# A change to a kernel

A Trainium2 kernel in Tile. Each change is traced through the code before it is run; then its result is given, and at the end why.

## The inputs

From the reference program:

~~~python
D_MODEL = 1024
BATCH = 1
SEQ = 2048
DEPTH = 1
GRID_W = 64
CTX_LEN = 256
D_MIX = D_MODEL
EPS = 1e-6
A_GROUPS = 4
A_WIDTH = D_MIX // 2
A_GROUP_DIM = A_WIDTH // A_GROUPS
CHUNK_A = 128
ROWS_PER_CHUNK = CHUNK_A // GRID_W
B_HEADS = 4
B_WIDTH = D_MIX - A_WIDTH
B_DV = B_WIDTH // B_HEADS
B_DK = B_DV // 2
B_KEY_WIDTH = B_HEADS * B_DK
GATE_RANK = 16
GATE_TAU = 16.0
CHUNK_B = 64
N_GROUPS = 8
EXPERTS_PER_GROUP = 8
N_EXPERTS = N_GROUPS * EXPERTS_PER_GROUP
TOP_K = 2
D_EXPERT = D_MODEL // 2
MOE_BLOCK = 128
OFF_AU = 0
OFF_AV = OFF_AU + A_WIDTH
OFF_BQ = OFF_AV + A_WIDTH
OFF_BR = OFF_BQ + B_KEY_WIDTH
OFF_BK = OFF_BR + B_WIDTH
OFF_BV = OFF_BK + B_KEY_WIDTH
OFF_BG = OFF_BV + B_WIDTH
D_IN = OFF_BG + 2 * GATE_RANK
kernel_name = 'hymba_gmlp_gla_hmoe_dit'
_drawn_inputs = setup_inputs
def setup_inputs(seed: int = 0) -> dict:
    key = jax.random.key(seed)
    ks = jax.random.split(key, 32)
    L, D = DEPTH, D_MODEL
    nrm = lambda k, shape, s: jax.random.normal(k, shape, jnp.float32) * s
    return {
        'x': nrm(ks[0], (BATCH, SEQ, D), 1.0),
        'c': nrm(ks[1], (BATCH, D), 1.0),
        'ctx': nrm(ks[2], (BATCH, CTX_LEN, D), 1.0),
        'c_ctx': nrm(ks[3], (D,), 1.0),
        'w_mod': nrm(ks[4], (L, D, 6 * D), 0.5 * D ** -0.5),
        'b_mod': nrm(ks[5], (L, 6 * D), 0.01),
        'g_norm1': 1.0 + nrm(ks[6], (L, D), 0.01),
        'w_in': nrm(ks[7], (L, D, D_IN), D ** -0.5),
        'ln_v_g': 1.0 + nrm(ks[8], (L, A_WIDTH), 0.01),
        'ln_v_b': nrm(ks[9], (L, A_WIDTH), 0.01),
        'w_sp': nrm(ks[10], (L, A_GROUPS, CHUNK_A, CHUNK_A), CHUNK_A ** -0.5),
        'b_sp': 1.0 + nrm(ks[11], (L, A_GROUPS, CHUNK_A), 0.01),
        'w_gate_up': nrm(ks[12], (L, 2, GATE_RANK, B_KEY_WIDTH), GATE_RANK ** -0.5),
        'b_gate': nrm(ks[13], (L, 2, B_KEY_WIDTH), 0.01),
        'g_gla': 1.0 + nrm(ks[14], (L, B_WIDTH), 0.01),
        'w_out': nrm(ks[15], (L, D_MIX, D), D_MIX ** -0.5),
        'g_norm2': 1.0 + nrm(ks[16], (L, D), 0.01),
        'w_router_g': nrm(ks[17], (L, D, N_GROUPS), D ** -0.5),
        'b_router_g': nrm(ks[18], (L, N_GROUPS), 0.01),
        'w_router_e': nrm(ks[19], (L, D, N_EXPERTS), D ** -0.5),
        'b_router_e': nrm(ks[20], (L, N_EXPERTS), 0.01),
        'w1': nrm(ks[21], (L, N_EXPERTS, D, D_EXPERT), D ** -0.5),
        'w3': nrm(ks[22], (L, N_EXPERTS, D, D_EXPERT), D ** -0.5),
        'w2': nrm(ks[23], (L, N_EXPERTS, D_EXPERT, D), D_EXPERT ** -0.5),
        'g_final': 1.0 + nrm(ks[24], (D,), 0.01),
    }
def setup_inputs(seed=0):
    import zlib
    import numpy as np
    out = dict(_drawn_inputs(seed))
    spreads = {}
    factors = {'ctx': 6.405,
     'c_ctx': 8.0,
     'b_mod': 4.192,
     'g_norm1': 8.0,
     'ln_v_g': 8.0,
     'ln_v_b': 8.0,
     'b_sp': 8.0,
     'b_gate': 8.0,
     'g_gla': 8.0,
     'g_norm2': 8.0,
     'b_router_g': 8.0,
     'b_router_e': 25.258,
     'g_final': 31.505}
    for name, (base, spread) in spreads.items():
        noise = np.random.default_rng([zlib.crc32(name.encode()), seed]).standard_normal(out[name].shape)
        drawn = base * np.exp(spread * noise) if base else spread * noise
        out[name] = __import__('jax').numpy.asarray(drawn.astype(out[name].dtype))
    for name, factor in factors.items():
        out[name] = (out[name] * factor).astype(out[name].dtype)
    return out
~~~

## The kernel

This version passes the check below. Parts that the changes do not touch are left out, as marked.

~~~python
from contextlib import ExitStack
import concourse.bass as bass
import concourse.tile as tile
from concourse import mybir
from concourse._compat import with_exitstack
F32 = mybir.dt.float32
F32R = mybir.dt.float32r
BF = mybir.dt.bfloat16
I32 = mybir.dt.int32
U32 = mybir.dt.uint32
AF = mybir.ActivationFunctionType
OP = mybir.AluOpType
AX = mybir.AxisListType
P = 128
S, D, LC = 2048, 1024, 256
KD = D // P
NT, NCT = S // P, LC // P
NP, NCP = NT // 2, NCT // 2
H, DK, DV, CB = 4, 64, 128, 64
G, NE, EG, F = 8, 64, 8, 512
KF = F // P
EPS = 1e-6
RS_C = 2.0 ** -65.56
@with_exitstack
def kernel_body(ctx: ExitStack, tc: tile.TileContext, a: dict, out: bass.AP):
    nc = tc.nc
    vec, act, pool, pe, sp = nc.vector, nc.scalar, nc.gpsimd, nc.tensor, nc.sync
    ctx.enter_context(tc.manual_schedule())
    const = ctx.enter_context(tc.tile_pool(name="const", bufs=1))
    dram = ctx.enter_context(tc.tile_pool(name="dram", bufs=1, space=bass.MemoryType.DRAM))
    ps1 = ExitStack()
    psp = ps1.enter_context(tc.tile_pool(name="ps", bufs=1, space=bass.MemoryType.PSUM))
    wa = ctx.enter_context(tc.tile_pool(name="wa", bufs=14))
    wb = ctx.enter_context(tc.tile_pool(name="wb", bufs=16))
    p1s = ExitStack()
    p1k = p1s.enter_context(tc.tile_pool(name="p1k", bufs=1))
    p1x = p1s.enter_context(tc.tile_pool(name="p1x", bufs=4))
    NB = {"tp": 2, "mm": 4, "aux": 2}
    def pt(tag, shape, name):
        return psp.tile(list(shape), F32, name=name, tag=tag, bufs=NB[tag])
    def dt(name, shape):
        return dram.tile(list(shape), F32, name=name)
# ... lines 43 to 46 left out
    mxD = dt("mxD", [NT, P, KD, P])
# ... lines 48 to 51 left out
    def rsqrt(sm, dst, src, scale, n):
        x = sm.tile([P, n], F32, name="rs_x", tag=f"rs_x{n}", bufs=2)
        t = sm.tile([P, n], F32, name="rs_t", tag=f"rs_t{n}", bufs=2)
        vec.tensor_scalar(x, src, scale, EPS, op0=OP.mult, op1=OP.add)
        vec.tensor_scalar(t.bitcast(I32), x.bitcast(I32), 1, 0x7FFFFFFF,
                          op0=OP.logical_shift_right, op1=OP.bitwise_xor)
        vec.tensor_scalar(dst, t, RS_C, None, op0=OP.mult)
        for _ in range(3):
            vec.scalar_tensor_tensor(t, dst, -0.5, dst, op0=OP.mult, op1=OP.mult)
            vec.tensor_tensor(t, t, x, op=OP.mult)
            vec.scalar_tensor_tensor(dst, t, 1.5, dst, op0=OP.add, op1=OP.mult)
    def split_w(raw, hi, lo):
        act.activation(hi, raw, AF.Copy)
        vec.tensor_tensor(lo, raw, hi.bitcast(F32), op=OP.subtract)
    def mm3(o, lh, ll, wh, wl, start, stop):
        pe.matmul(o, lh, wh, start=start, stop=False)
        pe.matmul(o, lh, wl, start=False, stop=False)
        pe.matmul(o, ll, wh, start=False, stop=stop)
    def wraw(stg, src, n, per, cols, tag="x", bufs=2):
        out_ = []
        for k0 in range(0, n, per):
            m = min(per, n - k0)
            raw = stg.tile([P, m, cols], F32, name="raw", tag=tag, bufs=bufs)
            sp.dma_start(out=raw, in_=src[:, k0:k0 + m])
            out_.append(raw)
        return out_
    def wsplit1(raw, wp, hs, ls):
        m, cols = raw.shape[1], raw.shape[2]
        hi = wp.tile([P, m, cols], F32R, name="hi", tag="w")
        lo = wp.tile([P, m, cols], F32R, name="lo", tag="w")
        split_w(raw, hi, lo)
        hs += [hi[:, i] for i in range(m)]
        ls += [lo[:, i] for i in range(m)]
    def cload(name, shape, src=None, dt=F32, p=const):
        t = p.tile(list(shape), dt, name=name)
        sp.dma_start(out=t, in_=a[name] if src is None else src)
        return t
    es = ExitStack()
    wk = es.enter_context(tc.tile_pool(name="p1a", bufs=1))
    XT = {}
    def xload(pr):
        isc = pr < 0
        XT[pr] = []
        for t in range(2):
            x = wk.tile([P, D], F32, name="x", tag="x", bufs=2)
            r0 = (2 * (pr + NCP if isc else pr) + t) * P
            sp.dma_start(out=x, in_=(a["ctx"] if isc else a["x"])[r0:r0 + P])
            XT[pr].append(x)
    cs = cload("cs", [P, KD, 2])
    sig = const.tile([P, KD, 2], F32, name="sig")
    act.activation(sig, cs, AF.Silu)
    aT = const.tile([P, KD, 2], F32, name="aT")
    shT = const.tile([P, KD, 2], F32, name="shT")
    mrow = wa.tile([2, 2, 512], F32, name="mrow0", tag="w"), wa.tile([2, 2, 512], F32, name="mrow1", tag="w")
    bmod = wa.tile([2, D], F32, name="bmod0", tag="w"), wa.tile([2, D], F32, name="bmod1", tag="w")
    mtile = [wb.tile([P, D], F32, name="wt", tag="w") for _ in range(2 * KD)]
# ... lines 108 to 110 left out
        sp.dma_start(out=mtile[i], in_=a["w_modA"][i // KD, i % KD])
# ... lines 112 to 115 left out
    sp.dma_start(out=bmod[1], in_=a["b_mod"][:, D:2 * D].to_broadcast([2, D]))
# ... lines 117 to 120 left out
    trs = wk.tile([P, 4, P], F32R, name="trs")
# ... lines 122 to 124 left out
    wuw = wk.tile([98, H, 2, DK], F32, name="wuw", tag="la")
# ... lines 126 to 130 left out
        sp.dma_start(out=wuw[96:98, :, d, :],
                     in_=a["b_gate"][d:d + 1].rearrange("r (h k) -> r h k", h=H).to_broadcast([2, H, DK]))
    wuw = wuw.rearrange("r h d k -> r (h d k)")
    wup = wk.tile([98, 512], F32R, name="wup")
    wuh = wk.tile([98, 512], F32R, name="wuh", tag="lah")
    isb = wk.tile([98, 2], F32, name="isb")
# ... lines 137 to 140 left out
    dec = p1k.tile([P, 2 * (NT + NCT), H], F32, name="dec")
    qh, ql, rh, rl = [], [], [], []
    kgh, kgl, vh, vl, uh, ul, ah, al = ([] for _ in range(8))
    zgT = [wk.tile([98, P], F32R, name=f"zgT{i}") for i in range(2)]
    for z in zgT:
        vec.memset(z[96:98].bitcast(F32), 1.0)
    sf = [wk.tile([64, 512], F32, name=f"sf{i}") for i in range(2)]
    vec.memset(sf[0], 0.0)
    tt = wk.tile([P, 4, P], F32, name="tt")
    wsp = wk.tile([P, 4, P], F32, name="wsp")
    lng = wk.tile([P, 4], F32, name="lng")
    nsf = 0
    SSQ = {}
    def xsq(pr):
        ss = SSQ[pr] = wk.tile([P, 2], F32, name="ss", tag="ss")
        for t in range(2):
            sq = wk.tile([P, D], BF, name="sq", tag="ke")
            act.activation(sq, XT[pr][t], AF.Square, accum_out=ss[:, t:t + 1])
    def xnorm(pr):
        rs = wk.tile([P, 2], F32, name="rs", tag="rs")
        rsqrt(wk, rs, SSQ[pr], 1.0 / D, 2)
        for t in range(2):
            vec.tensor_scalar(XT[pr][t], XT[pr][t], rs[:, t:t + 1], None, op0=OP.mult)
    XH, XL = {}, {}
    def xhl_new(pr, g):
        for X, n in ((XH, "xh"), (XL, "xl")):
            if g == 0:
                X[pr] = []
            X[pr].append(p1x.tile([P, 2, 256], F32R, name=n, tag=n))
        return XH[pr][-1], XL[pr][-1]
    def xtr(pr, g):
# ... lines 172 to 178 left out
        xf = wk.tile([P, 2, 256], F32, name="xf", tag="xf", bufs=2)
# ... lines 180 to 184 left out
        vec.tensor_tensor(xl, xf, xh.bitcast(F32), op=OP.subtract)
        if not isc:
            pool.dma_start(out=xD[pr, :, 2 * g:2 * g + 2], in_=xf)
    LHL = {}
    KG, PV, KZ, VV, LA, PB, PR, KDt, KE = ({} for _ in range(9))
    def lhs(pr, t, k):
        ts = slice(t * P, (t + 1) * P)
        return XH[pr][k // 2][:, k % 2, ts], XL[pr][k // 2][:, k % 2, ts]
    def kv_mm(pr, t, k0, k1):
        ti = 2 * pr + t
# ... lines 195 to 201 left out
        if k1 == KD:
            kz = KZ[ti] = wk.tile([P, 352], F32, name="kz", tag="kz", bufs=2)
            act.activation(kz[:, 0:288], KG[ti], AF.Copy)
            zh = wk.tile([P, 32], F32R, name="zh", tag="zh")
# ... lines 206 to 208 left out
            VV[ti] = wk.tile([P, 512], F32, name="vv", tag="vv", bufs=2)
# ... lines 210 to 212 left out
    def zg_t(ti):
        pz = pt("tp", [96, P], "pz")
        pe.transpose(pz, KZ[ti][:, 256:352], ident)
        vec.tensor_copy(zgT[ti % 2][0:96], pz)
    def lg_mm(ti):
        lg = pt("aux", [P, 512], "lg")
        pe.matmul(lg, zgT[ti % 2], wup, start=True, stop=True)
        LA[ti] = wk.tile([P, 512], F32, name="la", tag="la")
        e1 = wk.tile([P, 512], F32, name="e1", tag="e1")
        act.activation(e1, lg, AF.Abs)
        act.activation(e1, e1, AF.Exp, scale=-1.0)
        act.activation(e1, e1, AF.Ln, bias=1.0)
        vec.scalar_tensor_tensor(LA[ti], lg, 0.0, e1, op0=OP.min, op1=OP.subtract)
        LHL[ti] = [wk.tile([P, 512], F32R, name=n, tag=n) for n in ("lah", "lal")]
        split_w(LA[ti], *LHL[ti])
    def pb_mm(ti):
# ... lines 229 to 232 left out
        def sums(ps, tri):
            for d in range(2):
                for i in range(2):
                    pe.matmul(ps[:, d], tri[d], lav[i][:, d], start=i == 0, stop=i == 1)
# ... lines 237 to 245 left out
        if not isc:
            en = wk.tile([P, 2, H, DK], F32, name="en", tag="e1")
            act.activation(en, pb, AF.Exp, scale=-1.0)
            KE[ti] = wk.tile([P, H, 2, DK], F32, name="ke", tag="ke")
            for d in range(2):
                vec.tensor_tensor(KE[ti][:, :, d], kk, en[:, d], op=OP.mult)
        er = wk.tile([P, 2, H, DK], F32, name="er", tag="er")
        act.activation(er, pr_, AF.Exp)
        KDt[ti] = wk.tile([P, H, 2, DK], F32, name="kd", tag="kd")
        for d in range(2):
            vec.tensor_tensor(KDt[ti][:, :, d], kk, er[:, d], op=OP.mult)
        if not isc:
            eb = wk.tile([P, 512], F32, name="eb", tag="lal")
# ... lines 259 to 261 left out
    def pk_tr(ti):
        pk = pt("tp", [P, 512], "pk")
        for h in range(H):
            pe.transpose(pk[:, h * P:(h + 1) * P], KE[ti][:, h].rearrange("p d k -> p (d k)"), ident)
        kt = wk.tile([P, 512], F32, name="kt", tag="er")
        vec.tensor_copy(kt, pk)
        pool.dma_start(out=kveD[ti, :, 0:512], in_=kt)
    def pkv_mm(ti):
        nonlocal nsf
        ci = 2 * (ti + NCT)
        for c in range(2):
# ... lines 273 to 282 left out
            kb = wk.tile([P, 512], F32, name="kb", tag="kb", bufs=2)
# ... lines 284 to 289 left out
    sc = [p1k.tile([P, 512], F32, name=f"sc{i}") for i in range(2)]
    pool.memset(sc[0][64:128], 0.0)
    nsb = 0
    def back(ci, tag="kbb"):
        nonlocal nsb
        s0, s1 = sc[nsb % len(sc)], sc[(nsb + 1) % len(sc)]
        nsb += 1
        kb = wk.tile([P, 512], F32, name="kbb", tag=tag, bufs=2)
        sp.dma_start(out=kb[64:128], in_=kvbD[ci])
        for h in range(H):
            hs = slice(h * P, (h + 1) * P)
            pool.tensor_scalar(s1[64:128, hs], s0[64:128, hs], dec[64:128, ci, h:h + 1], None, op0=OP.mult)
        pool.tensor_tensor(s1[64:128], s1[64:128], kb[64:128], op=OP.add)
    T = NT - 1
    PU, PAV, GU, GA = {}, {}, {}, {}
    def u_mm(pr, cp, i):
        if i == 0:
            PU[pr, cp] = pt("mm", [P, 2, 256], "pu")
        cs_ = slice((2 * cp + i) * P, (2 * cp + i + 1) * P)
        for k in range(KD):
            mm3(PU[pr, cp][:, i], uh[k][:, cs_], ul[k][:, cs_], XH[pr][k // 2][:, k % 2], XL[pr][k // 2][:, k % 2],
                k == 0, k == KD - 1)
    def u_gelu(pr, cp):
        GU[cp] = wk.tile([P, 2, 256], F32, name="gu", tag="gu", bufs=2)
        act.activation(GU[cp], PU[pr, cp], AF.Gelu_apprx_tanh)
    def av_mm(pr, t, k0, k1):
        if k0 == 0:
            PAV[t] = pt("mm", [P, 512], "pav")
        for k in range(k0, k1):
            lh, ll = lhs(pr, t, k)
            mm3(PAV[t], lh, ll, ah[k], al[k], k == 0, k == KD - 1)
    def av_ln(t):
        ga = GA[t] = wk.tile([P, 4, P], F32, name="ga", tag="ga", bufs=2)
        act.activation(ga, PAV[t], AF.Gelu_apprx_tanh)
        st = wk.tile([P, 4, 6], F32, name="st", tag="st")
        mv = wk.tile([P, 4, 2], F32, name="mv", tag="mv")
# ... lines 326 to 329 left out
        rs = wk.tile([P, 4], F32, name="rs4", tag="rs4")
# ... lines 331 to 333 left out
    def psx_mm(pr, t):
        ti, ga = 2 * pr + t, GA[t]
        ts = slice(t * P, (t + 1) * P)
        psx = pt("aux", [P, 4, P], "psx")
        for g in range(4):
            pe.matmul(psx[:, g], ga[:, g], wsp[:, g], start=True, stop=True)
        if ti < T:
            mf = wk.tile([P, 4, P], F32, name="mf", tag="mf")
        else:
            mf = wb.tile([P, 4, P], F32, name="mf", tag="w")
        for g in range(4):
            vec.scalar_tensor_tensor(mf[:, g], psx[:, g], lng[:, g:g + 1], tt[:, g], op0=OP.mult, op1=OP.add)
        for cp in range(2):
            vec.tensor_tensor(mf[:, 2 * cp:2 * cp + 2], mf[:, 2 * cp:2 * cp + 2], GU[cp][:, :, ts], op=OP.mult)
        (pool if ti < T else act).dma_start(out=mxD[ti, :, 0:4], in_=mf)
    act.preload_act_table_set("natural_log_exp_and_others")
    xsq(-1)
    pm = {}
    for half in range(2):
        for j in range(2):
            pm[j] = pt("mm", [P, 512], "pm")
        for k in range(KD):
            for j in range(2):
                pe.matmul(pm[j][0:2], sig[:, k], mtile[half * KD + k][:, j * 512:(j + 1) * 512],
                          start=k == 0, stop=k == KD - 1)
        for j in range(2):
            vec.tensor_tensor(mrow[half][:, j], pm[j][0:2], bmod[half][:, j * 512:(j + 1) * 512], op=OP.add)
        if half == 0:
            xnorm(-1)
            for i in range(2):
                wsplit1(raw_kg[i], wa, kgh, kgl)
    pmt = pt("aux", [P, 16, 2], "pmt")
    for c in range(16):
        pe.transpose(pmt[:, c], mrow[c // 8][:, (c // 4) % 2, (c % 4) * P:(c % 4 + 1) * P], ident[0:2, 0:2])
    wsplit1(raw_kg[2], wa, kgh, kgl)
    vec.tensor_copy(shT, pmt[:, 0:KD])
    vec.scalar_tensor_tensor(aT, pmt[:, KD:], 1.0, g1T[:, :, None].to_broadcast([P, KD, 2]), op0=OP.add, op1=OP.mult)
    for g in range(4):
        wsplit1(raw_v[g], wa, vh, vl)
        xtr(-1, g)
    pool.tensor_copy(wup[0:64], wuw[0:64])
    pool.tensor_copy(wuh, wuw)
    pool.tensor_tensor(wuw[64:98], wuw[64:98], wuh[64:98].bitcast(F32), op=OP.subtract)
    pool.tensor_scalar(wuw[64:98], wuw[64:98], isb[64:98, 1:2], None, op0=OP.mult)
    vec.scalar_tensor_tensor(wup[64:98], wuh[64:98].bitcast(F32), isb[64:98, 0:1], wuw[64:98], op0=OP.mult, op1=OP.add)
    xload(0)
    raw_ua = []
    def ua_load(i):
        src, k = (a["w_u"], i) if i < KD else (a["w_av"], i - KD)
        raw = wk.tile([P, 512], F32, name="raw", tag="gu" if i % 4 < 2 else "ga", bufs=2)
        sp.dma_start(out=raw, in_=src[:, k])
        raw_ua.append(raw)
    def ua_split(i):
        hs, ls = (uh, ul) if i < 4 else (ah, al)
        hi = wb.tile([P, 2, 512], F32R, name="hi", tag="w")
        lo = wb.tile([P, 2, 512], F32R, name="lo", tag="w")
        for j in range(2):
            split_w(raw_ua[2 * i + j], hi[:, j], lo[:, j])
            hs.append(hi[:, j])
            ls.append(lo[:, j])
    lnb = wk.tile([P, 512], F32, name="lnb", tag="er")
    bsp = wk.tile([1, 512], F32, name="bsp", tag="mf")
    sp.dma_start(out=wsp, in_=a["w_spT"])
    sp.dma_start(out=lng, in_=a["lngT"])
    sp.dma_start(out=lnb, in_=a["ln_v_b"].to_broadcast([P, 512]))
    sp.dma_start(out=bsp, in_=a["b_sp"])
# ... lines 400 to 411 left out
    kv_mm(-1, 1, 4, KD)
    ptt = pt("aux", [P, 4, P], "ptt")
    for g in range(4):
        pe.matmul(ptt[:, g], lnb[:, g * P:(g + 1) * P], wsp[:, g], start=True, stop=False)
# ... lines 416 to 430 left out
    for pr in range(NP):
# ... lines 432 to 434 left out
        if pr:
            psx_mm(pr - 1, 0)
        else:
            pkv_mm(-1)
        kv_mm(pr, 1, 0, 2)
# ... lines 440 to 446 left out
        if nx:
            xsq(pr + 1)
        else:
            raw_q = wraw(wk, a["w_q"], KD, 4, 256)
            raw_r = wraw(wk, a["w_r"], KD, 2, 512)
# ... lines 452 to 454 left out
        if nx:
            xnorm(pr + 1)
        else:
            for raw in raw_q:
                wsplit1(raw, wa, qh, ql)
        u_mm(pr, 0, 1)
        lg_mm(t1)
        u_mm(pr, 1, 0)
        pk_tr(t0)
        pkv_mm(t0)
        if not nx:
            for raw in raw_r[0:2]:
                wsplit1(raw, wa, rh, rl)
        u_mm(pr, 1, 1)
        pb_mm(t1)
        if not nx:
            for raw in raw_r[2:4]:
                wsplit1(raw, wa, rh, rl)
        u_gelu(pr, 0)
        u_gelu(pr, 1)
        if not nx:
            break
        for g in range(4):
# ... lines 478 to 498 left out
    QP, RP, KVE, SS = {}, {}, {}, {T: [None, None]}
    def c_s0(ti, c):
        SS[ti][c] = sc[nsb % len(sc)]
        sp.dma_start(out=SS[ti][c][0:64], in_=sD[2 * ti + c])
    def c_kv(ti):
        if ti == T:
            KVE[ti] = [wb.tile([P, 512], F32, name=f"kve{i}", tag="w") for i in range(3)]
        else:
            KVE[ti] = [wk.tile([P, 512], F32, name=f"kve{i}", tag=f"kve{i}", bufs=2) for i in range(3)]
        for i in (2, 0, 1):
            sp.dma_start(out=KVE[ti][i], in_=kveD[ti, :, i * 512:(i + 1) * 512])
    def q_mm(ti):
        QP[ti] = pt("mm", [P, 256], "pq")
        for k in range(KD):
            mm3(QP[ti], *lhs(ti // 2, ti % 2, k), qh[k], ql[k], k == 0, k == KD - 1)
    def r_mm(ti, k0, k1):
        if k0 == 0:
            RP[ti] = pt("mm", [P, 512], "prr")
        for k in range(k0, k1):
            mm3(RP[ti], *lhs(ti // 2, ti % 2, k), rh[k], rl[k], k == 0, k == KD - 1)
    q_mm(T)
    psx_mm(NP - 1, 0)
# ... lines 521 to 533 left out
    W, WT = {}, []
    NW, NR = 25, 28
    def wload(n):
        for m in range(len(W), min(n, len(seq))):
            if m < NR:
                WT.append((wa if m < 14 else wb if m < NW else wk).tile([P, D], F32, name=f"we{m}", tag="w" if m < NW else f"we{m}"))
            e, k = seq[m]
            W[e, k] = WT[m % NR]
            sp.dma_start(out=W[e, k], in_=a["w_e"][e, :, k * D:(k + 1) * D])
    es = ExitStack()
    wk = es.enter_context(tc.tile_pool(name="p1c", bufs=1))
    atf = wk.tile([P, H, P], F32, name="atf")
    atb = wk.tile([P, H, P], F32, name="atb")
    pool.memset(atf, 0.0)
    pool.memset(atb, 0.0)
    sc += [wk.tile([P, 512], F32, name=f"sc{i}") for i in range(2, 5)]
    nsb = 1
    back(2 * (T + NCT))
    QE, QT, AT, SR, PO, BO, XF = ({} for _ in range(7))
    def c_x(pr):
        XF[pr] = []
        for i in range(2):
            xf = wk.tile([P, 4, 256], F32, name="xfc", tag="x", bufs=2)
            sp.dma_start(out=xf, in_=xD[pr, :, 4 * i:4 * i + 4])
            XF[pr].append(xf)
    def c_split(pr, g):
        split_w(XF[pr][g // 2][:, 2 * (g % 2):2 * (g % 2) + 2], *xhl_new(pr, g))
    def c_st(ti):
        SS[ti] = [None, None]
        for c in (1, 0):
            c_s0(ti, c)
            if 2 * ti + c:
                back(2 * (ti + NCT) + c)
    def c_q(ti):
        pq = QP[ti]
        qe = QE[ti] = wk.tile([P, H, 2, DK], F32, name="qe", tag="qe")
        ebv = KVE[ti][2].rearrange("p (d h k) -> p d h k", d=2, h=H)
        for d in range(2):
            vec.scalar_tensor_tensor(qe[:, :, d], pq.rearrange("p (h k) -> p h k", h=H), DK ** -0.5, ebv[:, d],
                                     op0=OP.mult, op1=OP.mult)
    def c_r(ti):
        SR[ti] = wk.tile([P, 512], F32, name="sr", tag="sr", bufs=2)
        act.activation(SR[ti], RP[ti], AF.Silu)
    def c_qt(ti):
        pqt = pt("tp", [P, H, P], "pqt")
        for h in range(H):
            pe.transpose(pqt[:, h], QE[ti][:, h].rearrange("p d k -> p (d k)"), ident)
        QT[ti] = wk.tile([P, H, P], F32, name="qt", tag="qt", bufs=2)
        act.activation(QT[ti], pqt, AF.Copy)
    def c_att(ti):
        kt = KVE[ti][0].rearrange("p (h j) -> p h j", h=H)
        qt = QT[ti]
        paf = pt("aux", [P, H, P], "paf")
        pab = pt("aux", [P, H, P], "pab")
        for h in range(H):
            pe.matmul(paf[:, h], kt[0:64, h], qt[0:64, h], start=True, stop=True)
        for h in range(H):
            pe.matmul(pab[:, h], kt[64:128, h], qt[64:128, h], start=True, stop=True)
        vec.copy_predicated(atf, msk[:, 0:1].to_broadcast([P, H, P]), paf)
        vec.copy_predicated(atb, msk[:, 1:2].to_broadcast([P, H, P]), pab)
        AT[ti] = wk.tile([P, H, P], F32, name="at", tag="at")
        vec.tensor_tensor(AT[ti], atf, atb, op=OP.add)
    def c_o(ti):
        po = PO[ti] = pt("aux", [P, H, P], "po")
        qt = QT[ti]
        for h in range(H):
            hs = slice(h * P, (h + 1) * P)
            pe.matmul(po[:, h], AT[ti][:, h], KVE[ti][1][:, hs], start=True, stop=False, skip_group_check=True)
            for c in range(2):
                pe.matmul(po[64 * c:64 * c + 64, h], qt[:, h, 64 * c:64 * c + 64], SS[ti][c][:, hs],
                          start=False, stop=True, skip_group_check=True)
        ss = wk.tile([P, H], F32, name="ss4", tag="ss4")
        jk = wk.tile([P, H, P], BF, name="jk", tag="jk")
        for h in range(H):
            act.activation(jk[:, h], po[:, h], AF.Square, accum_out=ss[:, h:h + 1])
        rs = wk.tile([P, H], F32, name="rs4c", tag="rs4c")
        rsqrt(wk, rs, ss, 1.0 / DV, H)
        bo = BO[ti] = wk.tile([P, H, P], F32, name="bo", tag="bo")
# ... lines 612 to 614 left out
    def c_bt(ti):
        pbt = pt("tp", [P, H, P], "pbt")
        for h in range(H):
            pe.transpose(pbt[:, h], BO[ti][:, h], ident)
        mf = wk.tile([P, H, P], F32, name="mfc", tag="mfc")
        for h in range(H):
            act.activation(mf[:, h], pbt[:, h], AF.Copy, scale=ggl[:, h:h + 1])
        act.dma_start(out=mxD[ti, :, 4:8], in_=mf)
    MW, RO = {}, {}
    def mod2_load(i):
        for k in range(2 * i, 2 * i + 2):
            wt = MW[k // KD, k % KD] = wb.tile([P, D], F32, name="wt2", tag="w")
            sp.dma_start(out=wt, in_=a["w_modB"][k // KD, k % KD])
    macc = None
    g1b = wk.tile([P, D], F32, name="g1b")
    def mod2(i):
        nonlocal macc
        grp, k0 = i // 4, (i % 4) * 2
        if k0 == 0:
            macc = wk.tile([P, D], F32, name="macc", tag="macc")
            vec.memset(macc, 0.0)
            sp.dma_start(out=macc[0:1], in_=a["b_mod"][:, (2 + grp) * D:(3 + grp) * D])
        for k in range(k0, k0 + 2):
            wt = MW.pop((grp, k))
            vec.scalar_tensor_tensor(macc, wt, sig[:, k, 0:1], macc, op0=OP.mult, op1=OP.add)
    def mod2_mm(i):
        grp, k0 = i // 4, (i % 4) * 2
        if k0 == 6:
            bct = g1b if grp == 0 else wa.tile([P, D], F32, name="bct", tag="w")
            if grp == 2:
                gn2 = wb.tile([P, D], F32, name="gn2", tag="w")
                sp.dma_start(out=gn2, in_=a["g_norm2"].to_broadcast([P, D]))
            for j in range(2):
                c = slice(j * 512, (j + 1) * 512)
                pm = pt("mm", [P, 512], "pm2")
                pe.matmul(pm, ones, macc[:, c], start=True, stop=True)
                if grp == 2:
                    vec.scalar_tensor_tensor(bct[:, c], pm, 1.0, gn2[:, c], op0=OP.add, op1=OP.mult)
                else:
                    vec.tensor_copy(bct[:, c], pm)
            if grp:
                pool.dma_start(out=bcD[grp:grp + 1], in_=bct[0:1])
    oh_, ol_ = [], []
    def wo_load(k):
        RO[k] = wa.tile([P, D], F32, name="rawo", tag="w")
        sp.dma_start(out=RO[k], in_=a["w_o"][:, k])
        pool.tensor_tensor(RO[k], RO[k], g1b, op=OP.mult)
    def wo(k):
        raw = RO.pop(k)
        hi = wb.tile([P, D], F32R, name="hi", tag="w")
        lo = wb.tile([P, D], F32R, name="lo", tag="w")
        split_w(raw, hi, lo)
        oh_.append(hi)
        ol_.append(lo)
    ggl = cload("gglT", [P, H], p=wk)
    msk = cload("msk", [P, 2, P], dt=I32, p=wk)
    mod2_load(0)
    c_q(T)
    r_mm(T - 1, 0, 4)
    c_r(T)
    c_qt(T)
# ... lines 676 to 678 left out
    for it in range(NT):
        ti = T - it
        n = ti - 1
        if ti % 2 and n > 0:
            c_x(ti // 2 - 1)
        if n >= 0:
            if it:
                q_mm(n)
            c_q(n)
        c_o(ti)
        if n >= 0:
            if it:
                r_mm(n, 0, 4)
            c_qt(n)
            for g in range(2):
                if n > 0 and n % 2 == 0:
                    c_split(n // 2 - 1, g)
            r_mm(n, 4, KD)
            c_r(n)
            for g in range(2, 4):
                if n > 0 and n % 2 == 0:
                    c_split(n // 2 - 1, g)
        if n >= 1:
            c_kv(n - 1)
            c_st(n - 1)
        c_bt(ti)
        if n >= 0:
            c_att(n)
        if it:
            mod2_mm(it - 1)
        mod2(it)
        if it + 1 < NT:
            mod2_load(it + 1)
        if it >= 8:
            wo(it - 8)
        if 7 <= it < NT - 1:
            wo_load(it - 7)
    mod2_mm(T)
    MX = {}
    mf = wk.tile([P, KD, P], F32, name="mfd", tag="x", bufs=2)
    sp.dma_start(out=mf, in_=mxD[T])
    MX[T] = [wa.tile([P, KD, P], F32R, name=f"mx{i}", tag="w") for i in range(2)]
    split_w(mf, *MX[T])
    es.close()
    p1s.close()
    coh = const.tile([P, NE], F32, name="coh")
    vec.memset(coh, 0.0)
    es = ExitStack()
    wk = es.enter_context(tc.tile_pool(name="p1d", bufs=1))
    bc = [wk.tile([P, D], F32, name=f"bc{i}") for i in range(2)]
    wr = wk.tile([P, KD, G + NE], F32, name="wr")
    br = wk.tile([P, G + NE], F32, name="br")
    iota = wk.tile([P, NE], F32, name="iota")
    XR, HH, HN, HT = ({} for _ in range(4))
    def d_load(ti):
        mf = wk.tile([P, KD, P], F32, name="mfd", tag="x", bufs=2)
        sp.dma_start(out=mf, in_=mxD[ti])
        mh = wk.tile([P, KD, P], F32R, name="mhd", tag="mhd", bufs=2)
        ml = wk.tile([P, KD, P], F32R, name="mld", tag="mld", bufs=2)
        act.activation(mh, mf, AF.Copy)
        pool.tensor_tensor(ml, mf, mh.bitcast(F32), op=OP.subtract)
        MX[ti] = mh, ml
    def d_x(ti):
        x = XR[ti] = wk.tile([P, D], F32, name="xd", tag="xd", bufs=2)
        sp.dma_start(out=x, in_=a["x"][ti * P:(ti + 1) * P])
    for i in range(2):
        sp.dma_start(out=bc[i], in_=bcD[1 + i:2 + i].to_broadcast([P, D]))
    sh2b, a2b = bc
    pos = wk.tile([P, 2 * P], F32, name="pos")
    pool.iota(pos, pattern=[[1, 2 * P]], base=0, channel_multiplier=0, allow_small_or_imprecise_dtypes=True)
    tok1 = wk.tile([P, NT], F32, name="tok1")
    pool.iota(tok1, pattern=[[P, NT]], base=1, channel_multiplier=1, allow_small_or_imprecise_dtypes=True)
    off = wk.tile([P, 1], F32, name="off")
    vec.tensor_scalar(off, tok1[:, 0:1], float(S), None, op0=OP.add)
    slots = pt("mm", [P, 2, 2, NE], "slots")
    vec.memset(slots, 0.0)
    sp.dma_start(out=wr, in_=a["w_r72"])
    sp.dma_start(out=iota, in_=a["iota"])
    sp.dma_start(out=br, in_=a["b_r72"].to_broadcast([P, G + NE]))
    ti_f = wk.tile([P, 512, 2], F32, name="ti_f", tag="hn")
    pool.iota(ti_f[:, :, 0].rearrange("p (a b) -> p a b", b=P), pattern=[[0, 4], [1, P]], base=S,
              channel_multiplier=0, allow_small_or_imprecise_dtypes=True)
    pool.memset(ti_f[:, :, 1], 0.0)
    for i in range(2):
        pool.dma_start(out=tabD.rearrange("(p i r) c -> i p (r c)", p=P, i=2)[i],
                       in_=ti_f.rearrange("p r c -> p (r c)"))
    tok = wk.tile([P, NT], F32, name="tok")
    pool.iota(tok, pattern=[[P, NT]], base=0, channel_multiplier=1, allow_small_or_imprecise_dtypes=True)
    PM = {}
    def d_mix(ti, j, k0=0, k1=KD):
        mh, ml = MX[ti]
        if j == 0 and k0 == 0:
            HH[ti] = wk.tile([P, D], F32, name="hd", tag="hd", bufs=2)
        c = slice(j * 512, (j + 1) * 512)
        if k0 == 0:
            PM[ti, j] = pt("mm", [P, 512], "pmx")
        pm = PM[ti, j]
        for k in range(k0, k1):
            mm3(pm, mh[:, k], ml[:, k], oh_[k][:, c], ol_[k][:, c], k == 0, k == KD - 1)
        if k1 == KD:
            vec.tensor_tensor(HH[ti][:, c], pm, XR[ti][:, c], op=OP.add)
    def d_norm(ti):
        h = HH[ti]
        pool.dma_start(out=accD[ti * P:(ti + 1) * P], in_=h)
        ss = wk.tile([P, 1], F32, name="ssd", tag="ssd")
        act.activation(XR[ti], h, AF.Square, accum_out=ss)
        rs = wk.tile([P, 1], F32, name="rsd", tag="rsd")
        rsqrt(wk, rs, ss, 1.0 / D, 1)
        hn = HN[ti] = wk.tile([P, D], F32, name="hn", tag="hn")
        vec.scalar_tensor_tensor(hn, h, rs, a2b, op0=OP.mult, op1=OP.mult)
        (pool if ti else vec).tensor_tensor(hn, hn, sh2b, op=OP.add)
        pool.dma_start(out=hnD[ti * P:(ti + 1) * P], in_=hn)
    def d_tr(ti):
        ht = HT[ti] = wk.tile([P, KD, P], F32, name="ht", tag="ht")
        for q in range(2):
            tp = pt("tp", [P, 4, P], "tpd")
            for i in range(4):
                c = 4 * q + i
                pe.transpose(tp[:, i], HN[ti][:, c * P:(c + 1) * P], ident)
            act.activation(ht[:, 4 * q:4 * q + 4], tp, AF.Copy)
    RT = {}
    sm = lambda n, w=1, dt=F32: wk.tile([P, w], dt, name=n, tag=n)
    PL = {}
    def d_logit(ti):
        pl = PL[ti] = pt("aux", [P, G + NE], "pl")
        for k in range(KD):
            pe.matmul(pl, HT[ti][:, k], wr[:, k], start=k == 0, stop=k == KD - 1)
    def d_route(ti):
        L = wk.tile([P, G + NE], F32, name="L", tag="L")
        vec.tensor_tensor(L, PL[ti], br, op=OP.add)
        gm, gi, gif = sm("gm", 8), sm("gi", 8, U32), sm("gif")
        vec.max(gm, L[:, 0:8])
# ... lines 811 to 813 left out
        og, mk = sm("og", 8), wk.tile([P, G, EG], F32, name="mk", tag="mk")
# ... lines 815 to 819 left out
        le = sm("le", 8)
        vec.tensor_reduce(le, mk.rearrange("p g e -> p e g"), axis=AX.X, op=OP.add)
        m1, i1, f = sm("m1", 8), sm("i1", 8, U32), sm("f", 2)
        vec.max(m1, le)
# ... lines 824 to 826 left out
        vec.tensor_scalar(o1, iota[:, 0:8], f[:, 0:1], None, op0=OP.is_equal)
        vec.scalar_tensor_tensor(le2, o1, -3.0e38, le, op0=OP.mult, op1=OP.add)
        m2, i2 = sm("m2", 8), sm("i2", 8, U32)
        vec.max(m2, le2)
# ... lines 831 to 834 left out
        act.activation(e2, df, AF.Exp)
        vec.scalar_tensor_tensor(ef, gif.to_broadcast([P, 2]), 8.0, f, op0=OP.mult, op1=OP.add)
        oh = wk.tile([P, 2, NE], F32, name="oh", tag="oh")
        vec.tensor_tensor(oh, iota[:, None, :].to_broadcast([P, 2, NE]), ef[:, :, None].to_broadcast([P, 2, NE]),
                          op=OP.is_equal)
        ot = wk.tile([P, NE], F32, name="ot", tag="ot")
        vec.tensor_tensor(ot, oh[:, 0], oh[:, 1], op=OP.add)
        RT[ti] = e2, se, ot, oh, ef
    def d_rank(ti):
        e2, se, ot, oh, ef = RT[ti]
        dn = sm("dn")
        prk = pt("aux", [P, NE], "prk")
        pe.matmul(prk, low, ot, start=True, stop=False)
        pe.matmul(prk, ones, coh, start=False, stop=True)
        pair = const.tile([P, 2, 2], F32, name="pair", tag="pair", bufs=3)
        pool.tensor_copy(pair[:, :, 0], tok[:, ti:ti + 1].to_broadcast([P, 2]))
        what = wk.tile([P, 2, 2, NE], F32, name="what", tag="what")
        act.activation(what[:, :, 0], oh, AF.Copy, scale=tok1[:, ti:ti + 1])
        vec.scalar_tensor_tensor(dn, e2, 1.0, se, op0=OP.add, op1=OP.mult)
        vec.reciprocal(pair[:, 0, 1:2], dn)
        vec.tensor_tensor(pair[:, 1, 1:2], pair[:, 0, 1:2], e2, op=OP.mult)
        for i in range(2):
            act.activation(what[:, i, 1], oh[:, i], AF.Copy, scale=pair[:, i, 1:2])
        rk, at = sm("rk", 2), wk.tile([P, 2, 2 * P], F32, name="at", tag="at")
        ri = const.tile([P, 2], I32, name="ri", tag="ri", bufs=3)
        prod = wk.tile([P, 2, NE], F32, name="prod", tag="prod")
        vec.tensor_tensor(prod, oh, prk[:, None, :].to_broadcast([P, 2, NE]), op=OP.mult)
        vec.tensor_tensor(coh, coh, ot, op=OP.add)
        vec.tensor_reduce(rk, prod, axis=AX.X, op=OP.add)
        for i in range(2):
            vec.tensor_scalar(at[:, i], pos, rk[:, i:i + 1], None, op0=OP.is_equal)
        vec.scalar_tensor_tensor(ri, ef, float(S), rk, op0=OP.mult, op1=OP.add)
        SC[ti], TB[ti] = (ri, pair), (at, what)
    def d_tab(ti):
        at, what = TB[ti]
        for i in range(2):
            for b in range(2):
                pe.matmul(slots[:, b].rearrange("p i e -> p (i e)"), at[:, i, b * P:(b + 1) * P],
                          what[:, i].rearrange("p i e -> p (i e)"), start=False,
                          stop=ti == 0 and i == 1 and b == 1, skip_group_check=True)
    def d_scat(ti):
        ri, pair = SC[ti]
        for i in range(2):
            pool.indirect_dma_start(out=tabD, out_offset=bass.IndirectOffsetOnAxis(ap=ri[:, i:i + 1], axis=0),
                                    in_=pair[:, i], in_offset=None)
    SC, TB = {}, {}
    TRK = 5
    for it in range(NT):
        ti = T - it
        d_x(ti)
        if it + 1 < NT:
            d_load(ti - 1)
        if 4 <= it < 11:
            wload(2 * (it - 3))
        d_mix(ti, 0)
        if it >= 3:
            d_rank(ti + 3)
            d_scat(ti + 3)
        if it >= 2:
            d_logit(ti + 2)
            d_route(ti + 2)
        d_mix(ti, 1)
        if it >= 3:
            d_tab(ti + 3)
        if it:
            d_tr(ti + 1)
        d_norm(ti)
    xgr = [wb.tile([P, D], F32R, name=f"xg{i}", tag="w") for i in range(3)]
    xqr = [wb.tile([P, D], F32R, name="xq0", tag="w")]
    for x in xgr + xqr:
        pool.memset(x.bitcast(F32), 0.0)
    y2 = wb.tile([P, D], F32, name="y2", tag="w")
# ... lines 907 to 920 left out
    idx = const.tile([P, NB2], I32, name="idx")
    gate = const.tile([P, NB2], F32, name="gate")
    none = wk.tile([P, 2, NE], F32, name="none")
    vec.tensor_scalar(none, slots[:, :, 0], 0.0, off, op0=OP.is_equal, op1=OP.mult)
    vec.scalar_tensor_tensor(idx.rearrange("p (b e) -> p b e", b=2), slots[:, :, 0], -1.0, none, op0=OP.add, op1=OP.add)
    vec.tensor_copy(gate.rearrange("p (b e) -> p b e", b=2), slots[:, :, 1])
    es.close()
    nblk = const.tile([1, NE], I32, name="nblk")
    which = const.tile([1, NE + 1], I32, name="which")
    ps1.close()
    es = ExitStack()
    psp = es.enter_context(tc.tile_pool(name="pse", bufs=2, space=bass.MemoryType.PSUM))
    wk = es.enter_context(tc.tile_pool(name="moe", bufs=1))
    g2b = wk.tile([P, D], F32, name="g2b")
    col = lambda t, e: t[:, e:e + 1]
    def gath(x, ix):
        pool.indirect_dma_start(out=x, out_offset=None, in_=hnD,
                                in_offset=bass.IndirectOffsetOnAxis(ap=ix, axis=0),
                                bounds_check=S - 1, oob_is_err=False)
    xqr.append(wk.tile([P, D], F32R, name="xq1"))
# ... lines 941 to 947 left out
    sp.dma_start(out=g2b, in_=bcD[3:4].to_broadcast([P, D]))
    pc = psp.tile([P, NE], F32, name="pc", tag="th")
    pe.matmul(pc, ones, coh, start=True, stop=True)
    ci_ = wk.tile([1, NE], I32, name="ci_")
    vec.tensor_scalar(ci_, pc[0:1], float(P - 1), None, op0=OP.add)
    vec.tensor_scalar(nblk, ci_, 7, None, op0=OP.logical_shift_right)
    mor = wk.tile([1, NE + 2], F32, name="mor", tag="sh2")
    pair = wk.tile([1, NE + 1], F32, name="pair", tag="she")
    vec.memset(mor, 0.0)
    vec.tensor_scalar(mor[:, 1:NE + 1], pc[0:1], float(P), None, op0=OP.is_gt)
    vec.scalar_tensor_tensor(pair, mor[:, 1:], -2.0, mor[:, 0:NE + 1], op0=OP.mult, op1=OP.mult)
    vec.scalar_tensor_tensor(pair, mor[:, 0:NE + 1], 3.0, pair, op0=OP.mult, op1=OP.add)
    vec.tensor_tensor(which, pair, mor[:, 1:], op=OP.add)
    BOUND = "a count of at most S rows over blocks of P"
    xhl = [wk.tile([P, KD, P], F32R, name=n) for n in ("xhe", "xle")]
    def xprep(x, hl):
        xh, xl = hl
        tp = [psp.tile([P, 4, P], F32, name="tpe", tag="tpe") for _ in range(2)]
        for c in range(KD):
            pe.transpose(tp[c // 4][:, c % 4], x[:, c * P:(c + 1) * P], ident)
        for q in range(2):
            qs = slice(4 * q, 4 * q + 4)
            act.activation(xh[:, qs], tp[q], AF.Copy)
            vec.tensor_tensor(xl[:, qs], tp[q], xh[:, qs].bitcast(F32), op=OP.subtract)
        return hl
    def wsplit(raw, i, u, bufs):
        wh = wk.tile([P, 512], F32R, name="whe", tag="whe" + u, bufs=bufs)
        wl = wk.tile([P, 512], F32R, name="wle", tag="wle" + u, bufs=bufs)
        split_w(raw[:, i * 512:(i + 1) * 512], wh, wl)
        return wh, wl
    def splits(seq, n, split):
        pos = {v: i for i, v in enumerate(seq)}
        done, m = {}, 0
        def get(*v, n=n):
            nonlocal m
            if n == 0:
                return done[v]
            while m < min(pos[v] + n, len(seq)):
                done[seq[m]] = split(*seq[m])
                m += 1
            return done.pop(v) if n > 1 else None
        get.split = lambda: m // 2
        get.drop = done.pop
        return get
    LA, LX, LH, MID = 6, 3, 4, 2
    half = lambda l: [(e, k, i) for e, k in l for i in range(2)]
    ahead = splits(half(seq), LA, lambda e, k, i: wsplit(W[e, k], i, "", LA))
    def again(e, k0, k1):
        return splits(half([(e, k) for k in range(k0, k1)]), LX, lambda e, k, i: wsplit(W[e, k], i, "2", LX))
    def reload(e, k, i):
        wh = wk.tile([P, 512], F32R, name="whe", tag="whe2", bufs=LX)
        wl = wk.tile([P, 512], F32R, name="wle", tag="wle2", bufs=LX)
        raw = y2[:, F:]
        pool.dma_start(out=raw, in_=a["w_e"][e, :, k * D + i * 512:k * D + (i + 1) * 512])
        split_w(raw, wh, wl)
        return wh, wl
    def mm1(e, xx, ws=ahead, th=None):
        xh, xl = xx
        pa = [psp.tile([P, F], F32, name="pa", tag="pa") for _ in range(2)]
        for k in range(KD):
            if k == 2 and th is not None:
                hsplit(th, hx)
            for i in range(2):
                mm3(pa[i], xh[:, k], xl[:, k], *ws(e, k, i), k == 0, k == KD - 1)
        return pa
    def glu(pa, sh=None):
        if sh is None:
            sh = wk.tile([P, F], F32, name="she", tag="she")
        act.activation(sh, pa[0], AF.Silu)
        vec.tensor_tensor(sh, sh, pa[1], op=OP.mult)
        return sh
    hx = [wk.tile([P, KF, P], F32R, name=n) for n in ("hhe", "hle")]
    def hprep(sh, hx, tag="pa"):
        th = psp.tile([P, KF, P], F32, name="th", tag=tag)
        for i in range(KF):
            pe.transpose(th[:, i], sh[:, i * P:(i + 1) * P], ident)
        if hx is not None:
            hsplit(th, hx)
        return th
    def hsplit(th, hx):
        hh, hl = hx
        act.activation(hh, th, AF.Copy)
        vec.tensor_tensor(hl, th, hh.bitcast(F32), op=OP.subtract)
    def mm2(e, hx, py, k0, k1, ws=ahead):
        hh, hl = hx
        for k in range(k0, k1):
            for i in range(2):
                mm3(py[i], hh[:, k], hl[:, k], *ws(e, KD + k, i), k == 0, k == KF - 1)
    def pyt(tag="py"):
        return [psp.tile([P, 512], F32, name="py", tag=tag) for _ in range(2)]
    def yevac(py, gt, y=None):
        if y is None:
            y = wk.tile([P, D], F32, name="ye", tag="ye")
        for i in range(2):
            act.activation(y[:, i * 512:(i + 1) * 512], py[i], AF.Copy, scale=gt)
        pool.tensor_tensor(y, y, g2b, op=OP.mult)
        return y
    def scat(y, ix):
        pool.indirect_dma_start(out=accD, out_offset=bass.IndirectOffsetOnAxis(ap=ix, axis=0),
                                in_=y, in_offset=None, bounds_check=S - 1, oob_is_err=False,
                                compute_op=OP.add)
    sh2 = wk.tile([P, F], F32, name="sh2", tag="sh2")
    hx2 = [wk.tile([P, KF, P], F32R, name=n) for n in ("hh2", "hl2")]
    def more(e):
        n = nc.values_load(nblk[0:1, e:e + 1], engines=[mybir.EngineType.Pool], min_val=0, max_val=S // P,
                           skip_runtime_bounds_check_because=BOUND)
        with tc.If(n > 1, preferred_fallthrough_block=False):
            gath(xq[e % 2], col(idx, NE + e))
    def extra1(e, x, ws, sh, mid=None):
        xh, xl = (t.rearrange("p (k n) -> p k n", k=KD) for t in (xgr[e % 3], xqr[e % 2]))
        tp = [psp.tile([P, 4, P], F32, name="tpx", tag="pa") for _ in range(2)]
        for c in range(KD):
            pe.transpose(tp[c // 4][:, c % 4], x[:, c * P:(c + 1) * P], ident)
        for q in range(2):
            ws(e, 0, q, n=1)
            qs = slice(4 * q, 4 * q + 4)
            act.activation(xh[:, qs], tp[q], AF.Copy)
            vec.tensor_tensor(xl[:, qs], tp[q], xh[:, qs].bitcast(F32), op=OP.subtract)
# ... lines 1066 to 1069 left out
    def extra2(e, ws, ix, gt):
        py = pyt("pa")
        mm2(e, hx2, py, 0, KF, ws)
        scat(yevac(py, gt, y2), ix)
    def count(t, e, m):
        return nc.values_load(t[0:1, e:e + 1], min_val=0, max_val=m, skip_runtime_bounds_check_because=BOUND)
    def extras(e, w, mid=lambda: None):
        x = xq[(e + 1) % 2]
        with tc.If(w > 0, preferred_fallthrough_block=False) as some:
# ... lines 1079 to 1081 left out
            if e + 1 < NE:
                with tc.If(w < 3, preferred_fallthrough_block=True) as first:
                    extra1(e + 1, x, again(e + 1, 0, KD), sh2, mid)
                    n = count(nblk, e + 1, S // P)
                    with tc.If(n > 2, preferred_fallthrough_block=False):
                        with tc.For_i(2, n, 1) as i:
                            tb2 = wk.tile([P, 2], F32, name="tb2")
                            pool.dma_start(out=tb2, in_=tabD[bass.ds(i * P + (e + 1) * S, P)])
                            ix2 = wk.tile([P, 1], I32, name="ix2")
                            pool.tensor_copy(ix2, tb2[:, 0:1])
                            gath(x, ix2)
                            rl2 = lambda *v, n=0: None if n else reload(*v)
                            extra1(e + 1, x, rl2, y2[:, 0:F])
                            extra2(e + 1, rl2, ix2, tb2[:, 1:2])
                        hprep(sh2, hx2)
                with first.Else():
                    mid()
            else:
                mid()
        with some.Else():
# ... lines 1102 to 1112 left out
    for e in range(NE):
        if e + 1 < NE:
            sh = glu(mm1(e + 1, xx, th=th))
        else:
            hsplit(th, hx)
        py = pyt()
# ... lines 1119 to 1141 left out
    with tc.tile_pool(name="fin", bufs=1) as wk:
        gf = wk.tile([P, D], F32, name="gf")
        hf = [wk.tile([P, D], F32, name=f"hf{i}") for i in range(NT)]
        for h, ti in zip(hf, range(NT)):
            sp.dma_start(out=h, in_=accD[ti * P:(ti + 1) * P])
            if ti == 1:
                sp.dma_start(out=gf, in_=a["g_final"].to_broadcast([P, D]))
        for g in range(0, NT, 2):
            ss = wk.tile([P, 2], F32, name="ssf", tag="ssf", bufs=2)
            for i in range(2):
                sq = wk.tile([P, D], BF, name="sqf", tag="sqf")
                act.activation(sq, hf[g + i], AF.Square, accum_out=ss[:, i:i + 1])
            rs = wk.tile([P, 2], F32, name="rsf", tag="rsf", bufs=2)
# ... lines 1155 to 1159 left out
def _layout(inp):
    import numpy as np
    A = {k: np.asarray(v) for k, v in inp.items()}
# ... lines 1163 to 1191 left out
    same = j // CB == i // CB
# ... lines 1193 to 1198 left out
    z["iota"] = np.tile(np.arange(NE, dtype=np.float32), (P, 1))
    return {k: np.ascontiguousarray(v) for k, v in z.items()}
def kernel(**inputs):
# ... lines 1202 to 1208 left out
    for name, v in z.items():
        arrays[f"in_{name}_dram"] = v
        aps[name] = nc.dram_tensor(f"in_{name}_dram", v.shape, mybir.dt.from_np(v.dtype), kind="ExternalInput").ap()
    out = nc.dram_tensor("out_0_dram", (S, D), F32, kind="ExternalOutput").ap()
# ... lines 1213 to 1217 left out
~~~

## The check

Each version is built for the chip and then run in the instruction-level simulator with its race detector on. The run must end, and the outputs must be finite and agree with the reference within bounds. A version can fail by a data race, a semaphore race, a deadlock, NaN or inf, wrong values, a read of memory that it has not written, or a refusal by the build. The simulator fills memory that was never written with NaN and refuses most reads of bytes that still belong to an earlier tile. Tile gives a tile its slot at its first write; tiles of one tag take their slots in the order in which the code first writes them, while other ready work may be reordered; a deadlock over slots is found when the kernel is built.

## Change 1, to the kernel above

~~~diff
--- before.py
+++ after.py
@@ -666,6 +666,17 @@
         split_w(raw, hi, lo)
         oh_.append(hi)
         ol_.append(lo)
+    MX, MF, XR, PM = {}, [], {}, {}
+    def d_x(ti, pl=None, tag="xd"):
+        x = XR[ti] = (pl or wk).tile([P, D], F32, name="xd", tag=tag, **({} if pl else {"bufs": 2}))
+        sp.dma_start(out=x, in_=a["x"][ti * P:(ti + 1) * P])
+    def d_mm(ti, j):
+        mh, ml = MX[ti]
+        c = slice(j * 512, (j + 1) * 512)
+        pm = PM[ti, j] = pt("mm", [P, 512], "pmx")
+        for k in range(KD):
+            mm3(pm, mh[:, k], ml[:, k], oh_[k][:, c], ol_[k][:, c], k == 0, k == KD - 1)
+    M2 = [[0], [1], [2], [3], [4], [5, 6], [7], [8], [9, 10], [11], [12], [13, 14], [15], [], [], []]
     ggl = cload("gglT", [P, H], p=wk)
     msk = cload("msk", [P, 2, P], dt=I32, p=wk)
     mod2_load(0)
@@ -701,24 +712,34 @@
         if n >= 1:
             c_kv(n - 1)
             c_st(n - 1)
+        if n < 0:
+            d_mm(T, 0)
+            d_mm(T, 1)
         c_bt(ti)
         if n >= 0:
             c_att(n)
-        if it:
-            mod2_mm(it - 1)
-        mod2(it)
-        if it + 1 < NT:
-            mod2_load(it + 1)
-        if it >= 8:
-            wo(it - 8)
-        if 7 <= it < NT - 1:
-            wo_load(it - 7)
-    mod2_mm(T)
-    MX = {}
-    mf = wk.tile([P, KD, P], F32, name="mfd", tag="x", bufs=2)
-    sp.dma_start(out=mf, in_=mxD[T])
-    MX[T] = [wa.tile([P, KD, P], F32R, name=f"mx{i}", tag="w") for i in range(2)]
-    split_w(mf, *MX[T])
+        for i in M2[it - 1] if it else ():
+            mod2_mm(i)
+        for i in M2[it]:
+            mod2(i)
+        for i in M2[it + 1] if it + 1 < NT else ():
+            mod2_load(i)
+        if 7 <= it < 15:
+            wo(it - 7)
+        if 6 <= it < 14:
+            wo_load(it - 6)
+        if it == NT - 3:
+            for i in range(2):
+                mf = wk.tile([P, KD, P], F32, name="mfd", tag="x", bufs=2)
+                sp.dma_start(out=mf, in_=mxD[T - i])
+                MF.append(mf)
+        if it == NT - 2:
+            for i in range(2):
+                MX[T - i] = [wa.tile([P, KD, P], F32R, name=f"mx{j}", tag="w") for j in range(2)]
+                split_w(MF[i], *MX[T - i])
+                d_x(T - i, wa, "w")
+    for j in range(2):
+        d_mm(T - 1, j)
     es.close()
     p1s.close()
     coh = const.tile([P, NE], F32, name="coh")
@@ -729,7 +750,7 @@
     wr = wk.tile([P, KD, G + NE], F32, name="wr")
     br = wk.tile([P, G + NE], F32, name="br")
     iota = wk.tile([P, NE], F32, name="iota")
-    XR, HH, HN, HT = ({} for _ in range(4))
+    HH, HN, HT = ({} for _ in range(3))
     def d_load(ti):
         mf = wk.tile([P, KD, P], F32, name="mfd", tag="x", bufs=2)
         sp.dma_start(out=mf, in_=mxD[ti])
@@ -738,9 +759,6 @@
         act.activation(mh, mf, AF.Copy)
         pool.tensor_tensor(ml, mf, mh.bitcast(F32), op=OP.subtract)
         MX[ti] = mh, ml
-    def d_x(ti):
-        x = XR[ti] = wk.tile([P, D], F32, name="xd", tag="xd", bufs=2)
-        sp.dma_start(out=x, in_=a["x"][ti * P:(ti + 1) * P])
     for i in range(2):
         sp.dma_start(out=bc[i], in_=bcD[1 + i:2 + i].to_broadcast([P, D]))
     sh2b, a2b = bc
@@ -750,8 +768,6 @@
     pool.iota(tok1, pattern=[[P, NT]], base=1, channel_multiplier=1, allow_small_or_imprecise_dtypes=True)
     off = wk.tile([P, 1], F32, name="off")
     vec.tensor_scalar(off, tok1[:, 0:1], float(S), None, op0=OP.add)
-    slots = pt("mm", [P, 2, 2, NE], "slots")
-    vec.memset(slots, 0.0)
     sp.dma_start(out=wr, in_=a["w_r72"])
     sp.dma_start(out=iota, in_=a["iota"])
     sp.dma_start(out=br, in_=a["b_r72"].to_broadcast([P, G + NE]))
@@ -764,19 +780,13 @@
                        in_=ti_f.rearrange("p r c -> p (r c)"))
     tok = wk.tile([P, NT], F32, name="tok")
     pool.iota(tok, pattern=[[P, NT]], base=0, channel_multiplier=1, allow_small_or_imprecise_dtypes=True)
-    PM = {}
-    def d_mix(ti, j, k0=0, k1=KD):
-        mh, ml = MX[ti]
-        if j == 0 and k0 == 0:
+    def d_mix(ti, j):
+        if j == 0:
             HH[ti] = wk.tile([P, D], F32, name="hd", tag="hd", bufs=2)
         c = slice(j * 512, (j + 1) * 512)
-        if k0 == 0:
-            PM[ti, j] = pt("mm", [P, 512], "pmx")
-        pm = PM[ti, j]
-        for k in range(k0, k1):
-            mm3(pm, mh[:, k], ml[:, k], oh_[k][:, c], ol_[k][:, c], k == 0, k == KD - 1)
-        if k1 == KD:
-            vec.tensor_tensor(HH[ti][:, c], pm, XR[ti][:, c], op=OP.add)
+        if (ti, j) not in PM:
+            d_mm(ti, j)
+        vec.tensor_tensor(HH[ti][:, c], PM[ti, j], XR[ti][:, c], op=OP.add)
     def d_norm(ti):
         h = HH[ti]
         pool.dma_start(out=accD[ti * P:(ti + 1) * P], in_=h)
@@ -881,8 +891,14 @@
     TRK = 5
     for it in range(NT):
         ti = T - it
-        d_x(ti)
-        if it + 1 < NT:
+        if it > 1:
+            d_x(ti)
+        if it == 2:
+            slots = pt("mm", [P, 2, 2, NE], "slots")
+            vec.memset(slots, 0.0)
+        if it == 0:
+            d_load(T - 2)
+        if it > 1 and ti:
             d_load(ti - 1)
         if 4 <= it < 11:
             wload(2 * (it - 3))
~~~

### Trace

1. The diff, hunk by hunk.
   - Hunk 1 adds `MX, MF, XR, PM`, `d_x` (optional pool and tag), `d_mm` (PSUM tag "mm") and the schedule `M2`.
   - Hunk 2 puts `d_mm(T, 0/1)` before the last `c_bt`. It drives `mod2*` from `M2` and moves `wo`/`wo_load` one trip earlier. It loads two `mfd` tiles (tag "x") at it=13, splits them into four `wa` tiles with two x tiles in `wa` at it=14, and runs `d_mm(T-1, j)` after the loop.
   - Hunk 3 drops `XR` from the later dicts. Hunk 4 drops the old `d_x`.
   - Hunk 5 removes the early `slots` allocation and memset.
   - Hunk 6 makes `d_mix` reuse `PM` when the entry is present.
   - Hunk 7 changes the `d_x`/`d_load` guards and allocates `slots` at it=2.

2. Does `M2` cover each mod2 index once and keep `macc` intact? The 16 entries hold 0 to 15 in order. `mod2(i)` opens a new `macc` at i=0,4,8,12, and `mod2_mm(i)` consumes it at i=3,7,11,15.
   - it=4: `mod2_mm(3)`, then `mod2(4)`.
   - it=7: `mod2_mm(7)`, then `mod2(8)`.
   - it=10: `mod2_mm(11)`, then `mod2(12)`.
   - it=13: `mod2_mm(15)`.

   The pairs [5,6], [9,10], [13,14] contain neither an opener nor a closer. The one-buffer `macc` is always read by the matmul before the next memset is emitted, so it closes.

3. Are the weights of each mod2 loaded first? `mod2_load(0)` stands before the loop, and trip it loads `M2[it+1]`. At it=4, indices 5 and 6 put four entries in `MW`, keyed (k//8, k%8); `mod2` pops (i//4, (i%4)*2 and the next). For i=5 the load uses k=10,11, giving (1,2),(1,3), and the pop gives the same. Closed.

4. Is `g1b` complete before `wo_load(0)`? It is written by `vec.tensor_copy(bct[:, c], pm)` in `mod2_mm(3)` at it=4. `wo_load(0)` runs at it=6. `wo(0)` at it=7 pops `RO[0]`; the last are `wo_load(7)` at it=13 and `wo(7)` at it=14. All eight `oh_` entries exist before `d_mm` at it=15.

5. Does `wb` (16 slots) suffice?
   - it=10: three `wo` calls have left 6 tiles, the loads of index 12 hold 2, and `gn2` makes 9. After `mod2(12)` the loads of 13 and 14 take 4, and `wo(3)` brings the output weights to 8, 13 at most counting `gn2`.
   - it=11: 13 and 14 are consumed, `mod2_load(15)` takes 2, output weights 10.
   - it=12: `mod2(15)` releases them, 12 held.
   - it=14: 16 held, nothing else live.

   The earlier `kve` tiles and `mf` of tile T have their readers before the loop or in its first trip. Full at it=14, but never over.

6. Does `wa` (14 slots) suffice? `qh, ql` take 2*2=4 and `rh, rl` take 4*2=8, so 12. At it=13 `RO[6]` and `bct` make 14. `wo(6)` then releases `RO[6]`, and `wo_load(7)` takes a slot. Its SP DMA waits for act and vec on `RO[6]`, or for the pool DMA out of `bct`, which precedes the pool multiply of `wo_load(7)`. No cycle there.

   At it=14 the new demand is 6 tiles: 4 MX and 2 x. The last readers of the 12 are `q_mm(0)`, `r_mm(0, 0, 4)` and `r_mm(0, 4, KD)` in that same trip, emitted earlier, and `wo(7)` also precedes. What could PE need from later SP work in order to finish `r_mm(0)`? `c_kv(0)` and `c_st(0)` were issued at it=13. Nothing remains, so the waits point backwards only.

7. Are the tag "x" buffers free at it=13? `c_x` runs for odd ti with n>0, last at ti=3 (it=12) for pair 0. `c_split(0, g)` for all four g happens in that trip, n=2. At it=13, `XF[0]` has had its reads emitted; both `mfd` tiles are 8*128*4=4096 bytes, as are the `xfc` tiles. Closed.

8. Is `mxD[T]` and `mxD[T-1]` whole by then? The right halves come from `c_bt(15)` at it=0 and `c_bt(14)` at it=1. The left halves come from `psx_mm(NP-1, ...)`: tile 14 is printed before the loop, while tile 15 falls in the left-out lines 521 to 533. The old code read `mxD[T]` after the loop and tile 14 later. The moved read still comes after the printed writers, and the DRAM tile is tracked. The tile 15 call is not visible; its early place is suggested by its `ti < T` branch and the one-pair `GU` tiles.

9. PSUM tag "mm", four banks. At it=15 neither `q_mm` nor `r_mm` runs, and `M2[14]` is empty, so there is no `pm2`. `QP[0]` was read by `c_q(0)` and `RP[0]` by `c_r(0)` at it=14. The two `d_mm(T, j)` and two `d_mm(T-1, j)` then hold all four banks. Who asks for a fifth before one is released? In phase D, it=0 and it=1 find `PM` present and only add. `slots` first writes at it=2, after the adds of `d_mix(T, 0)` and `d_mix(T, 1)` in vec order. No deadlock; three banks rotate afterwards, as before.

10. Are the written bits of `slots` safe? `d_tab` uses `start=False` onto `vec.memset(slots, 0.0)`. The Trainium skill's PSUM page says a seed of zero gives the same sum whether the bits are set or clear. The first `d_tab` is at it=3, after the memset, and no `start=True` matmul goes to that bank while `slots` lives. Closed.

11. Phase D inputs. `d_x` runs in the loop for ti=13 to 0; 15 and 14 sit in `wa`. `d_load(13)` is at it=0, `d_load(12)` at it=2, and `d_load(0)` when ti=1. Each MX entry exists before its `d_mm`, and `mhd`/`mld` hold at most two. `wload` starts at it=4, after `d_norm` of 15 and 14 has written `XR` for the last time, so the 14 `wa` weights find room by it=10.

12. Do tiles outlive their pools? `es.close()` and `p1s.close()` end p1c and the p1 pools. `PM` is in `psp`, MX and XR in `wa`, `oh_` in `wb`, all still open. `wk` inside `d_x` resolves at call time to p1d. SBUF does not grow.

13. Operands: `d_mm` issues the old `mm3` shapes, 128 by 512 F32R, one bank. The splits use act and vec on SBUF. All legal.

14. Weighing. The riskiest new accesses are the six `wa` tiles at it=14 and the four held "mm" banks. The first is closed by `r_mm(n, 4, KD)` emitted earlier in the trip, the second by `if (ti, j) not in PM` together with the first write of `slots` at it=2, after the adds in vec order. No fault was found, so the forecast is a pass; the residual doubt is in the left-out lines before the loop.

Verdict before the run: it passes the check (chance of passing: 88 in 100).

### Result

The version passed the check.

## Why change 1 passed

A near version deadlocked:

~~~text
DeadlockException: Deadlock detected!
Tile slots_8332 (needed by I-8333, InstMemset from kernel.py::772) is waiting for a slot of tag 'mm' of pool 'ps' (bufs=4); all of that tag's slots are held by pmx_8200, pmx_8225, pmx_8261, pmx_8286.
Tile mfd_8570 (needed by I-8571, InstDMACopy from kernel.py::756) is waiting for a slot of tag 'x' of pool 'p1d' (bufs=2); all of that tag's slots are held by mfd_8375, mfd_8421.
If the tiles on a line above must be live at the same time, raise bufs= for their tag or give some of them another tag.
  line 1226, in kernel: with _tile.TileContext(nc) as tc:
~~~

From that version to this one:

~~~diff
--- before.py
+++ after.py
@@ -769,6 +769,4 @@
     off = wk.tile([P, 1], F32, name="off")
     vec.tensor_scalar(off, tok1[:, 0:1], float(S), None, op0=OP.add)
-    slots = pt("mm", [P, 2, 2, NE], "slots")
-    vec.memset(slots, 0.0)
     sp.dma_start(out=wr, in_=a["w_r72"])
     sp.dma_start(out=iota, in_=a["iota"])
@@ -896,6 +894,11 @@
         if it > 1:
             d_x(ti)
-        if ti > 1:
-            d_load(ti - 2)
+        if it == 2:
+            slots = pt("mm", [P, 2, 2, NE], "slots")
+            vec.memset(slots, 0.0)
+        if it == 0:
+            d_load(T - 2)
+        if it > 1 and ti:
+            d_load(ti - 1)
         if 4 <= it < 11:
             wload(2 * (it - 3))
~~~

The risky place is PSUM tag "mm" with its four banks (`NB = {"tp": 2, "mm": 4, "aux": 2}`). Both `d_mm(T, j)` and both `d_mm(T - 1, j)` write `pmx` tiles before phase D. Their last readers are the Vector adds in `d_mix`, `vec.tensor_tensor(HH[ti][:, c], PM[ti, j], XR[ti][:, c], op=OP.add)`, at it=0 and it=1.

The near version allocated `slots` and ran `vec.memset(slots, 0.0)` ahead of that loop. Its message names the wait: `slots_8332` needs an "mm" slot, and all four are held by `pmx_8200`, `pmx_8225`, `pmx_8261`, `pmx_8286`. The memset stands in Vector order before the only adds that free them, so neither can go first. The skill page's strict FIFO makes the Vector queue run its instructions in the order they are issued. That the adds are issued behind the memset is read from the code order and `tc.manual_schedule()`; the slot rule is the checker's.

Here `if it == 2:` puts the memset after all four adds and still ahead of the first `d_tab`, at it=3. The zero seed keeps `start=False` sound whatever the written bits.

The message's second line has `mfd_8570` waiting on tag 'x' of 'p1d'. It is likely a knock-on: Scalar and Pool work emitted behind `d_norm(T)`, such as the split of the second `mfd` tile, waits for `HH`. The split of the first `mfd` tile is emitted before `d_norm(T)`, and that tile is not among those held: the two held are the second and the third. The near version also ran `d_load(ti - 2)`; whether either edit alone would pass is not run.

On a chip. No chip run of this version is shown, and a pass in the simulator leaves that open.

The trace in hindsight. The forecast was right. Step 9 decided it: it counts the four `pmx` banks, asks who wants a fifth, and closes with the `slots` write at it=2 after the Vector adds, which is the cycle the near version's message prints. Step 10 adds that the memset still precedes the first `d_tab`, and step 11 keeps `mhd` and `mld` within two buffers. Step 8 rested on left-out lines for the left half of tile 15, which it admits; the pass settles that `mxD[T]` is written before the moved read in the simulator. The pass also settles the slot order of the six `wa` tiles in step 6.

To carry over. When, under `tc.manual_schedule()`, matmuls are hoisted ahead of a phase and their PSUM tiles fill every bank of a tag, and the next first write to that tag is on the engine that reads them, check that it stands, in that engine's order, after the reads that free a bank and still before its own first use.
